# A change to a kernel

A Trainium2 kernel in Tile. Each change is traced through the code before it is run; then its result is given, and at the end why.

## The inputs

From the reference program:

~~~python
D_MODEL = 1024
BATCH = 1
SEQ = 256
DEPTH = 2
GRID_W = 64
CTX_LEN = 256
N_MIXERS = 3
N_CONV_LAYERS = (DEPTH + 2) // N_MIXERS
N_RET_LAYERS = (DEPTH + 1) // N_MIXERS
N_ATT_LAYERS = DEPTH // N_MIXERS
CONV_WIDTH = 31
RET_HEADS = 4
RET_QK_DIM = D_MODEL // RET_HEADS
RET_V_DIM = 2 * D_MODEL // RET_HEADS
RET_CHUNK = 128
ATT_Q_HEADS = 16
ATT_KV_HEADS = 4
ATT_HEAD_DIM = 64
ATT_WINDOW = 128
ATT_BLOCK = 128
FFN_HIDDEN = -(-8 * D_MODEL // (3 * 256)) * 256
ROPE_BASE = 10000.0
NORM_EPS = 1e-6
NEG_INF = -1e30
kernel_name = 'hybrid_conv_retention_swa_dit'
_drawn_inputs = setup_inputs
def setup_inputs(seed: int = 0) -> dict:
    key = jax.random.key(seed)
    ks = iter(jax.random.split(key, 32))
    nrm = lambda shape, scale: jax.random.normal(next(ks), shape, jnp.float32) * scale
    D = D_MODEL
    ret_proj = 2 * RET_HEADS * RET_QK_DIM + 2 * RET_HEADS * RET_V_DIM
    att_proj = (ATT_Q_HEADS + 2 * ATT_KV_HEADS) * ATT_HEAD_DIM
    gam = 1.0 - np.exp(np.linspace(np.log(1.0 / 32), np.log(1.0 / 512), RET_HEADS))
    dec_logit = jnp.asarray(np.log(gam / (1.0 - gam)), jnp.float32)
    return {
        'x': nrm((BATCH, SEQ, D), 1.0),
        'c': nrm((BATCH, D), 1.0),
        'ctx': nrm((BATCH, CTX_LEN, D), 1.0),
        'c_ctx': nrm((D,), 1.0),
        'ada_w': nrm((DEPTH, D, 6 * D), 0.5 * D ** -0.5),
        'ada_b': nrm((DEPTH, 6 * D), 0.01),
        'norm_mix': 1.0 + nrm((DEPTH, D), 0.02),
        'norm_ffn': 1.0 + nrm((DEPTH, D), 0.02),
        'conv_w1': nrm((N_CONV_LAYERS, D, 2 * D), D ** -0.5),
        'conv_b1': nrm((N_CONV_LAYERS, 2 * D), 0.01),
        'conv_dw': nrm((N_CONV_LAYERS, CONV_WIDTH, D), CONV_WIDTH ** -0.5),
        'conv_dw_b': nrm((N_CONV_LAYERS, D), 0.01),
        'conv_norm': 1.0 + nrm((N_CONV_LAYERS, D), 0.02),
        'conv_w2': nrm((N_CONV_LAYERS, D, D), D ** -0.5),
        'ret_w_in': nrm((N_RET_LAYERS, D, ret_proj), D ** -0.5),
        'ret_decay_f': dec_logit[None] + nrm((N_RET_LAYERS, RET_HEADS), 0.1),
        'ret_decay_b': dec_logit[None] + nrm((N_RET_LAYERS, RET_HEADS), 0.1),
        'ret_w_out': nrm((N_RET_LAYERS, RET_HEADS * RET_V_DIM, D), (RET_HEADS * RET_V_DIM) ** -0.5),
        'att_w_qkv': nrm((N_ATT_LAYERS, D, att_proj), D ** -0.5),
        'att_q_norm': 1.0 + nrm((N_ATT_LAYERS, ATT_HEAD_DIM), 0.02),
        'att_k_norm': 1.0 + nrm((N_ATT_LAYERS, ATT_HEAD_DIM), 0.02),
        'att_sink': nrm((N_ATT_LAYERS, ATT_Q_HEADS), 0.5),
        'att_w_o': nrm((N_ATT_LAYERS, ATT_Q_HEADS * ATT_HEAD_DIM, D), (ATT_Q_HEADS * ATT_HEAD_DIM) ** -0.5),
        'ffn_w_gu': nrm((DEPTH, D, 2 * FFN_HIDDEN), D ** -0.5),
        'ffn_w_down': nrm((DEPTH, FFN_HIDDEN, D), FFN_HIDDEN ** -0.5),
    }
def setup_inputs(seed=0):
    import zlib
    import numpy as np
    out = dict(_drawn_inputs(seed))
    spreads = {}
    factors = {'ada_b': 3.517,
     'norm_mix': 6.812,
     'norm_ffn': 6.538,
     'conv_b1': 8.0,
     'conv_dw_b': 8.0,
     'conv_norm': 8.0}
    for name, (base, spread) in spreads.items():
        noise = np.random.default_rng([zlib.crc32(name.encode()), seed]).standard_normal(out[name].shape)
        drawn = base * np.exp(spread * noise) if base else spread * noise
        out[name] = jnp.asarray(drawn.astype(out[name].dtype))
    for name, factor in factors.items():
        out[name] = (out[name] * factor).astype(out[name].dtype)
    return out
~~~

## The kernel

This version passes the check below. Parts that the changes do not touch are left out, as marked.

~~~python
from contextlib import ExitStack
import numpy as np
import concourse.bass as bass
from concourse import mybir
from concourse._compat import with_exitstack
F32 = mybir.dt.float32
F32R = mybir.dt.float32r
I32 = mybir.dt.int32
AF = mybir.ActivationFunctionType
ALU = mybir.AluOpType
PSUM = bass.MemoryType.PSUM
P = 128
D = 1024
KC = D // P
TOK = 256
TAPS = 31
PAD = TAPS // 2
HID = 2816
HC = HID // P
HEADS = 4
DK = 256
DV = 512
EPS = 1e-6
CST_W = 292
_SM = {}
_o = 0
for _n, _w in (("cT", 256), ("ab", 96), ("ng", 32), ("b1", 16), ("dw", KC * TAPS), ("dwb", 8),
               ("cn", 8), ("dec", 8)):
    _SM[_n] = (_o, _o + _w)
    _o += _w
SMALL_W = _o
ADA_PAIRS = [(f, 8 + f) for f in range(8)]
ADA_PAIRS += [(16 + 2 * i, 17 + 2 * i) for i in range(4)]
ADA_PAIRS += [(24 + f, 32 + f) for f in range(8)]
ADA_ROWS = (2, 4, 6, 8, 9, 17, 18, 19)
ADA_PE = [i for i in range(20) if i not in ADA_ROWS]
ROWS_AT = [(0, 2), (1, 1), (1, 1), (1, 1), (1, 1), (1, 1), (1, 1), (1, 1)]
K_PAIRS = 2
GROUPS = [0, 3, 3, 3, 3, 3, 6, 5]
POOL = [7, 7, 7, 7, 7, 7, 5, 4]
MAXG = 6
LATE = (5, 6, 7)
GLU_DVE = (7,)
TURN = [9, 1, 1, 2, 3, 9, 1, 5]
LO_AT = [18, 18, 20, 22]
W1_AHEAD = 3
CUT = 7
LO_DVE = (2, 3, 4, 5, 6, 7)
MEAN_AT = 4
Z4 = 2
WSPLIT = 4
K4 = 5
YW = TOK + 2 * PAD
W2_AT = 3
ADA_Z4 = (15, 16)
Z4_STEP = 9
PACC = 2
W2_FILL = 7
GATE_AT = 2
ADA_AUX = (10, 14, 17)
ADA_K4 = (11, 13, 14)
T2 = 5
CROW_AT = (5, 6)
GU_POOL = (0, 1)
W2_ENG = (1, 1)
CTX_AT = ((1, 3), (1, 4), (1, 6), (1, 7))
HD1 = 3
QK_POOL = (0, 1)
CTX1_AT = ((1, 2), (1, 3))
PIN_SPLIT = 1
V_POOL = 1
FFN_AT = (3, 3, 4, 2, 2)
OUT_W = 256
T3_W2 = (3, 4, 6, 7)
T3_DN = (2, 3, 4, 5)
@with_exitstack
def trunk_kernel(ctx: ExitStack, tc, x_in, ctx_in, cond, small, consts, rope, dist, ada, adas, adat,
                 w1a, w1b, dwd, w2, gu0, dn0, dn0l, wqk, wv, wg, wo, gu1, dn1, out):
    nc = tc.nc
    cp = ctx.enter_context(tc.tile_pool(name="cp", bufs=1))
    wp = ctx.enter_context(tc.tile_pool(name="wp", bufs=3))
    pA = ctx.enter_context(tc.tile_pool(name="pA", bufs=1))
    sp = ctx.enter_context(tc.tile_pool(name="sp", bufs=2))
    ps = ctx.enter_context(tc.tile_pool(name="ps", bufs=1, space=PSUM))
    pss = ExitStack()
    psa = pss.enter_context(tc.tile_pool(name="psa", bufs=1, space=PSUM))
    acc_pool = [psa, 4]
    cvs = ExitStack()
    cv = cvs.enter_context(tc.tile_pool(name="cv", bufs=1))
    def acc(name):
        return acc_pool[0].tile([P, 512], F32, tag="acc", name=name, bufs=acc_pool[1])
    def aux(name):
        return ps.tile([P, 512], F32, tag="aux", name=name, bufs=2)
    one = cp.tile([P, 1], F32, name="one")
    nc.gpsimd.memset(one, 1.0)
    tabl = cp.tile([P, 1], F32, name="tabl")
    nc.scalar.activation(tabl, one, AF.Silu)
    junk0 = cv.tile([P, 4, 2 * YW], F32, tag="z4", name="junk0", bufs=Z4).rearrange("p q t -> p (q t)")
    nc.scalar.dma_start(junk0[0:1, 0:2 * D], cond)
    sm = cp.tile([P, SMALL_W], F32, name="sm")
    nc.scalar.dma_start(sm, small)
    cst = cp.tile([P, CST_W], F32, name="cst")
    nc.scalar.dma_start(cst, consts)
    ident = cst[:, 0:128]
    sel = cst[:, 128:130]
    neg_mean0 = cst[:, 130:258]
    mean32 = cst[:, 258:290]
    sel2 = cst[:, 290:292]
    def smc(n):
        a, b = _SM[n]
        return sm[:, a:b]
    res = cp.tile([P, 4, D], F32, name="res")
    def load_tokens(src, t0):
        for t in range(2):
            nc.sync.dma_start(res[:, t0 + t, :], src[t * P:(t + 1) * P, :])
    crow0 = cv.tile([P, 4, 2 * YW], F32, tag="z4", name="crow0", bufs=Z4)
    crow0 = crow0.rearrange("p q t -> p (q t)")[:, 0:2 * D]
    for q in range(4):
        pc = aux("crow")
        for j in range(4):
            tc.keep_in_program_order(nc.tensor.matmul(pc[32 * j:32 * j + 32, :], one[0:1, :].to_broadcast([1, 32]),
                                 junk0[0:1, 512 * q:512 * q + 512], start=True, stop=True))
        nc.scalar.activation(crow0[:, 512 * q:512 * q + 512], pc, AF.Silu)
    load_tokens(x_in, 0)
    mods = [cp.tile([P, 48, 2], F32, name=f"mods{l}") for l in range(2)]
    modA = [[cp.tile([P, KC, 2], F32, name=f"modA{l}{j}") for j in range(2)] for l in range(2)]
    ab = smc("ab").rearrange("p (l c) -> p l c", l=2)
    ng = smc("ng").rearrange("p (l c) -> p l c", l=4)
    csil = cp.tile([P, KC, 32], F32, name="csil")
    nc.scalar.activation(csil.rearrange("p k c -> p (k c)"), smc("cT"), AF.Silu)
    pin = tc.keep_in_program_order
    def load(src, n=2048, name="w", also=lambda i: None):
        raw = wp.tile([P, 2048], F32, tag="raw", name="raw_" + name)
        also(nc.sync.dma_start(raw[:, :n], src))
        return raw
    def split_hi(raw, n, name, also=lambda i: None):
        out_ = []
        for c in range(0, n, 1024):
            m = min(1024, n - c)
            hi = wp.tile([P, 1024], F32R, tag="wh", name="wh_" + name, bufs=WSPLIT)
            lo = wp.tile([P, 1024], F32R, tag="wl", name="wl_" + name, bufs=WSPLIT)
            also(nc.scalar.activation(hi[:, :m], raw[:, c:c + m], AF.Copy))
            out_.append((hi, lo))
        return out_
    def split_lo(raw, n, parts, eng=None, also=lambda i: None):
        for i, (hi, lo) in enumerate(parts):
            c = 1024 * i
            m = min(1024, n - c)
            also((eng or nc.vector).tensor_tensor(lo[:, :m], raw[:, c:c + m], hi[:, :m].bitcast(F32), op=ALU.subtract))
    def weights(src, n=2048, name="w", also=lambda i: None, eng=None):
        raw = load(src, n, name)
        parts = split_hi(raw, n, name, also)
        split_lo(raw, n, parts, eng, also)
        return parts
    def weights_into(hi, lo, src, name, also=lambda i: None):
        raw = load(src, 2048, name)
        parts = [(hi[:, c:c + 1024], lo[:, c:c + 1024]) for c in (0, 1024)]
        for i, (a, b) in enumerate(parts):
            also(nc.scalar.activation(a, raw[:, 1024 * i:1024 * i + 1024], AF.Copy))
        split_lo(raw, 2048, parts, nc.gpsimd, also)
        return parts
    def kview(ws, width):
        per_ = 1024 // width
        def at(k, c=slice(0, None)):
            w = ws[k // per_]
            o = (k % per_) * width
            stop = width if c.stop is None else c.stop
            return w[0][:, o + c.start:o + stop], w[1][:, o + c.start:o + stop]
        return at
    def mm3(o, a, b, first, last, also=lambda i: None):
        also(nc.tensor.matmul(o, a[0], b[0], start=first, stop=False))
        also(nc.tensor.matmul(o, a[0], b[1], start=False, stop=False))
        also(nc.tensor.matmul(o, a[1], b[0], start=False, stop=last))
    def rsqrt(a, y, shape, also=lambda i: None):
        i1 = sp.tile(shape, I32, tag="rs_i", name="rs_i")
        nh = sp.tile(shape, F32, tag="rs_h", name="rs_h")
        tt = sp.tile(shape, F32, tag="rs_t", name="rs_t")
        also(nc.vector.tensor_scalar(i1, a.bitcast(I32), 1, None, op0=ALU.arith_shift_right))
        also(nc.vector.tensor_scalar(y.bitcast(I32), i1, -1.0, 1597463007.0, op0=ALU.mult, op1=ALU.add))
        also(nc.vector.tensor_scalar(nh, a, -0.5, None, op0=ALU.mult))
        for _ in range(3):
            also(nc.vector.tensor_tensor(tt, y, y, op=ALU.mult))
            also(nc.vector.tensor_tensor(tt, tt, nh, op=ALU.mult))
            also(nc.vector.scalar_tensor_tensor(y, tt, 1.5, y, op0=ALU.add, op1=ALU.mult))
    late_raw = []
    def ada_load(i, also=lambda i: None):
        if i in ADA_K4:
            raw = [sp.tile([P, 1024], F32, tag="k4", name=f"raw_ada{i}", bufs=K4) for _ in range(2)]
            for hf in range(2):
                also(nc.sync.dma_start(raw[hf], ada[ADA_PE.index(i), :, 1024 * hf:1024 * hf + 1024]))
        else:
            if late_raw:
                r = late_raw[0].tile([P, 2048], F32, tag="rawt", name=f"raw_ada{i}", bufs=2)
                also(nc.sync.dma_start(r, ada[ADA_PE.index(i)]))
            else:
                r = load(ada[ADA_PE.index(i)], name=f"ada{i}", also=also)
            raw = [r[:, 0:1024], r[:, 1024:2048]]
        return [r.rearrange("p (k c) -> p k c", c=256) for r in raw]
    def ada_sums(i, raw=None, get=aux, also=lambda i: None):
        raw = ada_load(i) if raw is None else raw
        pa = get(f"ada{i}")
        for k in range(KC):
            j = k % 4
            also(nc.tensor.matmul(pa[32 * j:32 * j + 32, 0:256], csil[:, k, :], raw[k // 4][:, j, :],
                                  start=(k < 4), stop=(k >= 4)))
        return pa
    def ada_rows(i, pa, also=lambda i: None):
        sb = sp.tile([P, 256], F32, tag="adasb", name="adasb", bufs=3)
        also(nc.scalar.activation(sb, pa[:, 0:256], AF.Copy))
        return sb
    def ada_cols(i, pa, sb, also=lambda i: None):
        for h in range(2):
            also(nc.tensor.matmul(pa[:, 256 + 2 * h:258 + 2 * h], sb[:, 128 * h:128 * h + 128], sel,
                                  start=True, stop=True))
    def ada_mods(i, pa, also=lambda i: None):
        for h in range(2):
            c = ADA_PAIRS[i][h]
            also(nc.scalar.activation(mods[0][:, c, :], pa[:, 256 + 2 * h:258 + 2 * h], AF.Identity,
                                      bias=ab[:, 0, c:c + 1]))
    def ada_block(i, raw=None):
        pa = ada_sums(i, raw)
        ada_cols(i, pa, ada_rows(i, pa))
        ada_mods(i, pa)
    def mod_scale(l, j, f0=0, f1=KC):
        c = 8 if j == 0 else 32
        g = ng[:, 2 * l + j, f0:f1].unsqueeze(2).to_broadcast([P, f1 - f0, 2])
        return nc.vector.scalar_tensor_tensor(modA[l][j][:, f0:f1, :], mods[l][:, c + f0:c + f1, :], 1.0, g,
                                              op0=ALU.add, op1=ALU.mult)
    def mod_AB(l, j, f, s):
        c = (0 if j == 0 else 24) + f
        return modA[l][j][:, f, s:s + 1], mods[l][:, c, s:s + 1]
    dr = ctx.enter_context(tc.tile_pool(name="dr", bufs=1, space=bass.MemoryType.DRAM))
    gate_rows = {}
    def gate_to_rows(l, j, also=lambda i: None):
        c = 16 if j == 0 else 40
        pt = aux(f"gr{l}{j}")
        cs = sp.tile([P, 2, KC], F32, tag="gcs", name="gcs")
        also(nc.scalar.activation(cs, mods[l][:, c:c + KC, :].rearrange("p c s -> p s c"), AF.Copy))
        also(nc.tensor.transpose(pt[0:16, 0:P], cs.rearrange("p s c -> p (s c)"), ident))
        sb = sp.tile([16, P], F32, tag="grow", name="grow")
        also(nc.scalar.activation(sb, pt[0:16, 0:P], AF.Copy))
        d = dr.tile([2, D], F32, name=f"grd{l}{j}")
        nc.sync.dma_start(d.rearrange("s (c p) -> (s c) p", p=P), sb)
        gate_rows[l, j] = d
    def gate_bc(l, j, s):
        g = sp.tile([P, D], F32, tag="k4", name=f"gate{l}{j}{s}", bufs=K4)
        nc.sync.dma_start(g, gate_rows[l, j][s:s + 1, :].to_broadcast([P, D]))
        return g
    def normed(tiles, xt=None, also=lambda i: None):
        n = len(tiles)
        outs = [xt[:, i, :] if xt is not None else sp.tile([P, D], F32, tag="k4", name="xn", bufs=K4)
                for i in range(n)]
        ss = sp.tile([P, n], F32, tag="ss", name="ss")
        for i, t in enumerate(tiles):
            also(nc.scalar.activation(outs[i], res[:, t, :], AF.Square, accum_out=ss[:, i:i + 1]))
        a = sp.tile([P, n], F32, tag="rs_a", name="rs_a")
        rstd = sp.tile([P, n], F32, tag="rstd", name="rstd")
# ... lines 258 to 262 left out
    def new_act(pool, name):
        return (pool.tile([P, KC, 512], F32R, tag="ah", name="ah_" + name),
                pool.tile([P, KC, 512], F32R, tag="al", name="al_" + name))
    def t2(name):
        return sp.tile([P, 512], F32, tag="t2", name=name, bufs=T2)
    def split_to(hi, lo, t, also=lambda i: None):
        also(nc.vector.tensor_copy(hi, t))
        also(nc.vector.tensor_tensor(lo, t, hi.bitcast(F32), op=ALU.subtract))
    def norm(l, j, s, tiles, h, c0):
        norm_T(l, j, s, normed(tiles), h, c0)
    def norm_T(l, j, s, xs, h, c0, also=lambda i: None):
        for _ in norm_parts(l, j, s, xs, h, c0, also):
            pass
    def norm_parts(l, j, s, xs, h, c0, also=lambda i: None, also_split=lambda i: None):
        w = P * len(xs)
        fb = 512 // w
        for f0 in range(0, KC, fb):
# ... lines 280 to 284 left out
            for fi in range(fb):
                A, B = mod_AB(l, j, f0 + fi, s)
# ... lines 287 to 289 left out
    def residual(t, n, pacc, gate, also=lambda i: None, c=None, w=512):
        c = 512 * n if c is None else c
        tmp = t2("rtmp")[:, 0:w]
        sl, o = slice(c, c + w), c - 512 * n
        also(nc.vector.tensor_tensor(tmp, pacc[:, o:o + w], gate[:, sl], op=ALU.mult))
        also(nc.vector.tensor_tensor(res[:, t, sl], res[:, t, sl], tmp, op=ALU.add))
    h = new_act(pA, "h0")
    load_tokens(ctx_in, 2)
    xn4 = cv.tile([P, 4, D], F32, tag="big", name="xn4")
    w1r, w1br, ada0 = {}, {}, {}
    def start_load(i):
        if i in ADA_ROWS:
            ada0[i] = [sp.tile([P, D], F32, tag="k4", name=f"raw_ada{i}", bufs=K4) for _ in range(2)]
            for c in range(2):
                pin(nc.sync.dma_start(ada0[i][c], adas[ADA_ROWS.index(i), :, D * c:D * c + D]))
        else:
            ada0[i] = ada_load(i, pin)
        if i < KC:
            w1r[i] = t2(f"raw_w1a{i}")
            pin(nc.sync.dma_start(w1r[i][:, 0:256 * K_PAIRS], w1a[i]))
    def w1_load(ch):
        if K_PAIRS <= ch < KC and ch not in w1br:
            w1br[ch] = load(w1b[ch - K_PAIRS], name=f"w1b{ch}", also=pin)
    def start_rows(f):
        for c in range(2):
            for s in range(2):
                pin(nc.vector.scalar_tensor_tensor(junk0[:, 0:D], ada0[f][c], 1.0, crow0[:, D * s:D * s + D],
                                                   op0=ALU.mult, op1=ALU.mult,
                                                   accum_out=mods[0][:, ADA_PAIRS[f][c], s:s + 1]))
                yield
        c0, c1 = ADA_PAIRS[f]
        m = mods[0][:, c0:c1 + 1:c1 - c0, :]
        bias = ab[:, 0, c0:c1 + 1:c1 - c0].unsqueeze(2).to_broadcast([P, 2, 2])
        pin(nc.vector.tensor_tensor(m, m, bias, op=ALU.add))
        yield
    xs = normed([0, 1], xn4[:, 0:2, :]) + normed([2, 3], xn4[:, 2:4, :])
    b1 = smc("b1")
    dw = smc("dw").rearrange("p (c t) -> p c t", c=KC)
    dwb = smc("dwb")
    cn = smc("cn")
    pa0 = [(acc(f"a{p}"), acc(f"g{p}")) for p in range(K_PAIRS)]
    w1a_w = {}
    def start_products(f, p):
        wh, wl = w1a_w[f]
        for g in range(2):
            c = slice(256 * p + 128 * g, 256 * p + 128 * g + 128)
            mm3(pa0[p][g], (wh[:, c], wl[:, c]), (h[0][:, f, :], h[1][:, f, :]), f == 0, f == KC - 1, pin)
    def start_sums(f):
        if f < KC and f not in ADA_ROWS:
            pa = ada_sums(f, ada0.pop(f), aux, pin)
            ada_mid0[f] = pa, ada_rows(f, pa, pin)
    def start_w(f):
        if f < KC:
            w1a_w[f] = split_hi(w1r[f], 256 * K_PAIRS, f"w1a{f}", pin)[0]
            split_lo(w1r[f], 256 * K_PAIRS, [w1a_w[f]], nc.gpsimd, pin)
    ada_mid0 = {}
    for n in range(3):
        start_load(n)
    start_sums(0)
    gens = {f: start_rows(f) for f in ADA_ROWS if f < 10}
    rows = [f for f in ADA_ROWS if f < 10 for _ in range(4)]
    def piece(n):
        for _ in range(min(n, len(rows))):
            next(gens[rows.pop(0)])
    for f in range(KC + 1):
        if f + 3 < KC:
            start_load(f + 3)
        elif f + 3 == KC:
            start_load(KC)
            w1_load(K_PAIRS)
            start_load(KC + 1)
            w1_load(K_PAIRS + 1)
        if f < KC:
            pt = aux("tr_start")
            for i in range(4):
                pin(nc.tensor.transpose(pt[:, P * i:P * i + P], xs[i][:, P * f:P * f + P], ident))
            if f == 1:
                start_products(0, 0)
            if f not in ADA_ROWS:
                ada_cols(f, *ada_mid0[f], pin)
                ada_mods(f, ada_mid0[f][0], pin)
            else:
                for _ in gens[f]:
                    pass
            pin(mod_scale(0, 0, f, f + 1))
            piece(ROWS_AT[f][0])
            t = t2("tmod")
            for s in range(2):
                A, B = mod_AB(0, 0, f, s)
                pin(nc.scalar.activation(t[:, TOK * s:TOK * s + TOK], pt[:, TOK * s:TOK * s + TOK], AF.Identity,
                                         scale=A, bias=B))
            if f == 0:
                start_w(0)
            split_to(h[0][:, f, :], h[1][:, f, :], t, pin)
            piece(ROWS_AT[f][1])
        if f > 1:
            start_products(f - 1, 0)
        start_sums(f + 1)
        start_w(f + 1)
        if f:
            start_products(f - 1, 1)
    yc = cv.tile([P, KC, 512], F32, tag="big", name="yc")
    def glu_gate(ch, pg):
        sg = cv.tile([P, 512], F32, tag="sg", name="sg", bufs=1)
        pin(nc.scalar.activation(sg, pg, AF.Sigmoid, bias=b1[:, KC + ch:KC + ch + 1]))
        return sg.rearrange("p (s t) -> p s t", s=2)
    def glu(ch, pa, sg):
        y = cv.tile([P, 2, YW], F32, tag="y", name="y", bufs=4)
        nc.gpsimd.memset(y[:, :, 0:PAD], 0.0)
        nc.gpsimd.memset(y[:, :, PAD + TOK:], 0.0)
        yv = y[:, :, PAD:PAD + TOK]
        av = pa.rearrange("p (s t) -> p s t", s=2)
        if ch in GLU_DVE:
            pin(nc.vector.scalar_tensor_tensor(yv, av, b1[:, ch:ch + 1], sg, op0=ALU.add, op1=ALU.mult))
        else:
            pin(nc.scalar.activation(yv, av, AF.Identity, bias=b1[:, ch:ch + 1]))
            pin(nc.gpsimd.tensor_tensor(yv, yv, sg, op=ALU.mult))
        return y
    def bounce_out(ch, y):
        yd = dr.tile([4, 32, 2 * YW], F32, name=f"yd{ch}")
        pin(nc.sync.dma_start(yd.rearrange("q c t -> (q c) t"), y.rearrange("p s t -> p (s t)")))
        return yd
    def bounce_in(ch, yd):
        n = GROUPS[ch]
        dg = cv.tile([P, MAXG, 4, 32], F32, tag="dg", name="dg", bufs=2)
        pin(nc.sync.dma_start(dg[:, :n], dwd[:, ch, :n]))
        z4 = cv.tile([P, 4, 2 * YW], F32, tag="z4", name="z4", bufs=Z4)
        w = 2 * YW - 3
        for s in range(4):
            pin(nc.sync.dma_start(z4[32 * s:32 * s + 32, :, 0:w], yd[:, :, s:s + w].rearrange("q c t -> c q t")))
        return z4, dg
    def dwconv_pe(ch, zd):
        cb = psa.tile([P, 512], F32, tag="cv", name=f"cv{ch}", bufs=2)
        n = GROUPS[ch]
        for g in range(n):
            z4, dg = zd
            for q in range(4):
                m = z4[:, q, :].rearrange("p (s t) -> p s t", s=2)[:, :, 4 * g:4 * g + TOK]
                pin(nc.tensor.matmul(cb[32 * q:32 * q + 32, :], dg[:, g, q, :], m,
                                     start=(g == 0), stop=(g == n - 1)))
        return cb
    def tap(ch, y, j):
        return y[:, :, j:j + TOK], dw[:, ch, j:j + 1]
    def dwconv_pool(ch, y, negm0):
        pacc = cv.tile([P, 2, TOK], F32, tag="pacc", name="pacc", bufs=PACC)
        a, w = tap(ch, y, TAPS - 1)
        pin(nc.scalar.activation(pacc, a, AF.Identity, scale=w, bias=dwb[:, ch:ch + 1]))
        for j in range(TAPS - POOL[ch], TAPS - 1):
            a, w = tap(ch, y, j)
            pr = cv.tile([P, 2, TOK], F32, tag="pr", name="pr", bufs=2)
            pin(nc.scalar.activation(pr, a, AF.Copy, scale=w))
            pin(nc.gpsimd.tensor_tensor(pacc, pacc, pr, op=ALU.add))
            if j == TAPS - POOL[ch] + 1:
                yield pacc
        if negm0 is not None:
            pin(nc.gpsimd.tensor_tensor(pacc, pacc, negm0.rearrange("p (s t) -> p s t", s=2), op=ALU.add))
        yield pacc
    def dwconv_dve(ch, y, pacc, cb, j0=0, j1=TAPS):
        late = ch in LATE
        dst = lacc[ch] if late else cb
        cacc = dst.rearrange("p (s t) -> p s t", s=2)
        b = 4 * GROUPS[ch]
        e = TAPS - POOL[ch]
        for j in range(max(b, j0), min(e, j1)):
            a, w = tap(ch, y, j)
            if j == b and (late or b == 0):
                pin(nc.vector.tensor_scalar(cacc, a, w, None, op0=ALU.mult))
            else:
                d = pacc if j >= b + TURN[ch] and (j - b) % 2 else cacc
                pin(nc.vector.scalar_tensor_tensor(d, a, w, d, op0=ALU.mult, op1=ALU.add))
        if j1 >= e:
            o = yc[:, ch, :].rearrange("p (s t) -> p s t", s=2)
            pin(nc.vector.tensor_tensor(o, pacc, cacc, op=ALU.add))
            if late:
                pin(nc.vector.tensor_tensor(o, o, cb.rearrange("p (s t) -> p s t", s=2), op=ALU.add))
    todo = [i for i in range(15, 20) if i not in ADA_ROWS]
    ada_raws = {}
    ada_mid = {}
    def begin(i):
        ada_mid[i] = ada_sums(i, ada_raws.pop(i), aux if i in ADA_AUX else acc, pin)
    def evict(i):
        ada_mid[i] = ada_mid[i], ada_rows(i, ada_mid[i], pin)
    def cols(i):
        ada_cols(i, *ada_mid[i], pin)
    def finish(i):
        ada_mods(i, ada_mid.pop(i)[0], pin)
    def fill_next():
        while len(ada_mid) > (1 if todo else 0):
            i = min(ada_mid)
            cols(i)
            finish(i)
        if todo:
            i = todo.pop(0)
            if i not in ada_raws:
                ada_raws[i] = ada_load(i, pin)
            begin(i)
            evict(i)
    pst = aux("stats")
    sqs = {}
    def square(ch):
        sqs[ch] = cv.tile([P, 512], F32, tag="sq", name="sq", bufs=2)
        pin(nc.scalar.activation(sqs[ch], yc[:, ch, :], AF.Square))
    def stats(ch):
        for i, src in enumerate((yc[:, ch, :], sqs.pop(ch))):
            q = 2 * (ch % 2) + i
            pin(nc.tensor.matmul(pst[32 * q:32 * q + 32, :], mean32, src, start=(ch < 2), stop=(ch >= KC - 2)))
    ys, zs4, cbs = {}, {}, {}
    def pair_half(ch, g, dst, w):
        c = slice(128 * g, 128 * g + 128)
        for k in range(KC):
            mm3(dst, w(k, c), (h[0][:, k, :], h[1][:, k, :]), k == 0, k == KC - 1, pin)
    def provisional_mean():
        pm = aux("mean0")
        pin(nc.tensor.matmul(pm, neg_mean0, yc[:, 0, :], start=True, stop=True))
        negm0 = t2("negm0")
        pin(nc.scalar.activation(negm0, pm, AF.Copy))
        return negm0
    def centre(c):
        pin(nc.gpsimd.tensor_tensor(yc[:, c, :], yc[:, c, :], negm0, op=ALU.add))
    w2r = {}
    w2p = {}
    def split_w2(n, i, eng=None, also=lambda i: None):
        raw = w2r[n, i]
        w2p[n, i] = split_hi(raw, 2048, f"w2_{n}{i}", also)
        split_lo(raw, 2048, w2p[n, i], eng, also)
    w1w = {}
    def w1_hi(ch):
        w1_load(ch)
        raw = w1br[ch]
        w1w[ch] = (raw, split_hi(raw, 2048, f"w1b{ch}", pin))
    def w1_lo(ch):
        raw, parts = w1w[ch]
        split_lo(raw, 2048, parts, nc.vector if ch in LO_DVE else nc.gpsimd, pin)
        w1w[ch] = kview(parts, 256)
    paccs = {}
    negm0 = None
    lacc = {}
    w1_hi(K_PAIRS)
    w1_lo(K_PAIRS)
    piece(len(rows))
    for f in (8, 9):
        for _ in gens[f]:
            pass
    sgs = [glu_gate(p, pa0[p][1]) if p == 0 else None for p in range(K_PAIRS)]
    for step in range(KC + 2):
        c = step - 2
        if step < KC:
# ... lines 537 to 539 left out
            else:
                pa, pg = acc(f"a{step}"), acc(f"g{step}")
                pair_half(step, 1, pg, w1w[step])
                sg = glu_gate(step, pg)
        if step == KC - 1:
            stats(0)
            stats(1)
            for i in LATE:
                lacc[i] = acc(f"lacc{i}")
        if c >= 0:
            if step == KC:
# ... lines 551 to 585 left out
            w1_hi(nxt)
        if step < KC:
            zs4[step] = None
            if GROUPS[step]:
                zs4[step] = bounce_in(step, bounce_out(step, ys[step]))
        if step == KC - 3:
            for i in (10, 11):
                ada_raws[i] = ada_load(i, pin)
            for i in range(2):
                w2r[0, i] = load(w2[0, i], name=f"w2_0{i}", also=pin)
        if step == KC - 1:
            for i, tag in ((12, "ah"), (13, "al")):
                t = pA.tile([P, 2048], F32, tag=tag, name=f"raw_ada{i}")
                pin(nc.sync.dma_start(t, ada[ADA_PE.index(i)]))
                ada_raws[i] = [t[:, 1024 * hf:1024 * hf + 1024].rearrange("p (k c) -> p k c", c=256) for hf in range(2)]
            ada_raws[14] = ada_load(14, pin)
        if step == Z4_STEP:
            for i in ADA_Z4:
                t = cv.tile([P, 4, 2 * YW], F32, tag="z4", name=f"raw_ada{i}", bufs=Z4).rearrange("p q t -> p (q t)")
                pin(nc.sync.dma_start(t[:, 0:2048], ada[ADA_PE.index(i)]))
                ada_raws[i] = [t[:, 1024 * hf:1024 * hf + 1024].rearrange("p (k c) -> p k c", c=256) for hf in range(2)]
            crow1 = [sp.tile([P, D], F32, tag="k4", name="crow1", bufs=K4) for s in range(2)]
            for s in range(2):
                pin(nc.sync.dma_start(crow1[s], cond[0:1, D * s:D * s + D].to_broadcast([P, D])))
        if 0 <= step - 1 < KC:
            parts = pool7 if step == KC else dwconv_pool(step - 1, ys[step - 1], negm0)
            for paccs[step - 1] in parts:
                pass
        if c >= 0:
            start = cut if step == KC - 1 else 0
            if nxt:
                dwconv_dve(c, ys[c], paccs[c], cbs[c], 0, LO_AT[c])
                w1_lo(nxt)
                start = LO_AT[c]
            dwconv_dve(c, ys.pop(c), paccs.pop(c), cbs.pop(c), start)
        elif nxt:
            w1_lo(nxt)
        if step == MEAN_AT + 1:
            for i in range(MEAN_AT - 1):
                centre(i)
        if MEAN_AT < step < KC:
            i = 2 * (step - MEAN_AT - 1)
            square(i)
            if step < KC - 1:
                square(i + 1)
        if step >= KC:
            if step == KC:
                finish(10)
                square(KC - 3)
                square(KC - 2)
                split_w2(0, 0, nc.gpsimd, pin)
            if step > KC:
                square(KC - 1)
    stats(KC - 1)
    srow = t2("srow")
    pin(nc.scalar.activation(srow, pst, AF.Copy))
    finish(11)
    evict(12)
    ptk = aux("stats_t")
    for t in range(4):
        pin(nc.tensor.matmul(ptk[:, 2 * t:2 * t + 2], srow[:, P * t:P * t + P], sel2, start=True, stop=True))
    pmd = aux("mean_bc")
    for q in range(4):
        pin(nc.tensor.matmul(pmd[32 * q:32 * q + 32, :], sel2[:, 0:1].to_broadcast([P, 32]), srow, start=True, stop=True))
    mb = cv.tile([P, 512], F32, tag="sq", name="mb", bufs=2)
    begin(13)
    cols(12)
    pin(nc.scalar.activation(mb, pmd, AF.Copy))
    evict(13)
    finish(12)
    for ch in range(KC):
        pin(nc.gpsimd.tensor_tensor(yc[:, ch, :], yc[:, ch, :], mb, op=ALU.subtract))
    st = cv.tile([P, 4, 2], F32, name="st")
    nc.vector.tensor_copy(st.rearrange("p t i -> p (t i)"), ptk[:, 0:8])
    md, vv = st[:, :, 0], st[:, :, 1]
    def token_row(cols, name):
        pb = aux(name)
        for t in range(4):
            pin(nc.tensor.matmul(pb[:, P * t:P * t + P], cols[:, t:t + 1].to_broadcast([P, P]), ident,
                                 start=True, stop=True))
        return pb
    mq = cv.tile([P, 4], F32, name="mq")
    va = cv.tile([P, 4], F32, name="va")
    rn = cv.tile([P, 4], F32, name="rn")
    nc.vector.tensor_tensor(mq, md, md, op=ALU.mult)
    nc.vector.scalar_tensor_tensor(va, vv, EPS, mq, op0=ALU.add, op1=ALU.subtract)
    rsqrt(va, rn, [P, 4])
    prs = token_row(rn, "rstd_bc")
    cols(13)
    finish(13)
    begin(14)
    evict(14)
    z = new_act(pA, "z")
    zts = {}
    def z_norm(ch):
        zts[ch] = t2("zt")
        pin(nc.vector.tensor_tensor(zts[ch], yc[:, ch, :], prs, op=ALU.mult))
    z_norm(0)
    for ch in range(KC):
        if ch + 1 < KC:
            z_norm(ch + 1)
        zs = t2("zs")
        nc.scalar.activation(zs, zts[ch], AF.Silu, scale=cn[:, ch:ch + 1])
        split_to(z[0][:, ch, :], z[1][:, ch, :], zs, pin)
        if ch == W2_AT:
            split_w2(0, 1, None, pin)
        if ch in CROW_AT:
            c = crow1[CROW_AT.index(ch)]
            pin(nc.scalar.activation(c, c, AF.Silu))
    cvs.close()
    pss.close()
    acc_pool[:] = [ctx.enter_context(tc.tile_pool(name="psb", bufs=1, space=PSUM)), 6]
    pB = ctx.enter_context(tc.tile_pool(name="pB", bufs=1))
    for i in range(2):
        w2r[1, i] = load(w2[1, i], name=f"w2_1{i}")
    late_raws = {17: load(adas[ADA_ROWS.index(17)], name="ada17", also=pin)}
    ads = ExitStack()
    ad = ads.enter_context(tc.tile_pool(name="ad", bufs=1))
    late_raw.append(ad)
    crow = ad.tile([P, 2, D], F32, name="crow")
    junk = ad.tile([P, D], F32, name="junk")
    for i in ADA_ROWS:
        if i > 17:
            late_raws[i] = ad.tile([P, 2048], F32, tag="rawt", name=f"raw_ada{i}", bufs=2)
            pin(nc.sync.dma_start(late_raws[i], adas[ADA_ROWS.index(i)]))
    def ada_next(i):
        l, c0 = (0, 40 + 2 * i) if i < 4 else (1, 2 * (i - 4))
        raw = ad.tile([P, 2048], F32, tag="rawt", name=f"raw_adat{i}", bufs=2)
        nc.sync.dma_start(raw, adat[i])
        raw = raw.rearrange("p (c k) -> p c k", c=2)
        both = l == 0 or c0 < 2 * KC
        for c in range(2):
            for s in range(2 if both else 1):
                pin(nc.vector.scalar_tensor_tensor(junk, raw[:, c, :], 1.0, crow[:, s, :], op0=ALU.mult, op1=ALU.mult,
                                                   accum_out=mods[l][:, c0 + c, s:s + 1]))
        for s in range(2 if both else 1):
            m = mods[l][:, c0:c0 + 2, s]
            pin(nc.vector.tensor_tensor(m, m, ab[:, l, c0:c0 + 2], op=ALU.add))
    def late_rows(i):
        raw = late_raws[i]
        c0, c1 = ADA_PAIRS[i]
        for c in range(2):
            for s in range(2):
                pin(nc.vector.scalar_tensor_tensor(junk, raw[:, D * c:D * c + D], 1.0, crow1[s], op0=ALU.mult, op1=ALU.mult,
                                                   accum_out=mods[0][:, (c0, c1)[c], s:s + 1]))
        m = mods[0][:, c0:c1 + 1:c1 - c0, :]
        bias = ab[:, 0, c0:c1 + 1:c1 - c0].unsqueeze(2).to_broadcast([P, 2, 2])
        pin(nc.vector.tensor_tensor(m, m, bias, op=ALU.add))
    adr = list(range(28))
    def fill_rows(n):
        for _ in range(min(n, len(adr))):
            ada_next(adr.pop(0))
    for n in range(2):
        pw = [acc(f"w2_{n}{t}") for t in range(4)]
        if n == 0:
            for i in late_raws:
                late_rows(i)
        if n:
            split_w2(n, 0, W2_ENG[0] and nc.gpsimd)
            split_w2(n, 1, W2_ENG[1] and nc.gpsimd)
            for s in range(2):
                nc.gpsimd.tensor_copy(crow[:, s, :], crow1[s])
        w = kview(w2p[n, 0] + w2p[n, 1], 512)
        order = ([(t, k) for k in range(KC) for t in range(4)] if n == 0
                 else [(t, k) for t in range(4) for k in range(KC)])
        for t, k in order:
            tk = slice(P * t, P * t + P)
            last = pin if n and t > 1 else (lambda i: None)
            mm3(pw[t], (z[0][:, k, tk], z[1][:, k, tk]), w(k), k == 0, k == KC - 1, last)
            if k == KC - 1:
                residual(t, n, pw[t], gates[t // 2], last)
            if (n, t, k) == (0, 3, GATE_AT):
                gate_to_rows(0, 0, pin)
                gates = [gate_bc(0, 0, 0), gate_bc(0, 0, 1)]
            if (t == 3 and k < W2_FILL) if n == 0 else (k == KC - 1 and t < 2):
                fill_next()
            if n and (t, k) == (1, KC - 1):
                while todo:
                    fill_next()
                fill_next()
                mod_scale(0, 1)
                h = new_act(pB, "h0f")
                x0 = normed([0, 1], None, pin)
            if n and t == 3:
                if k == 0:
                    parts = norm_parts(0, 1, 0, x0, h, 0, pin)
                if k in T3_W2:
                    next(parts)
    x1 = normed([2, 3], None, pin)
    nc.gpsimd.memset(mods[1], 0.0)
    gates = None
    def gu_products(j, w, pa, pb, c0, c1, parts=None):
        for g, dst in enumerate((pa, pb)):
            c = slice(128 * g, 128 * g + 128)
            for k in range(KC):
                mm3(dst[:, c0:c1], w(k, c), (h[0][:, k, c0:c1], h[1][:, k, c0:c1]), k == 0, k == KC - 1,
                    pin if parts else lambda i: None)
                if parts and (g, k) in CTX_AT:
                    next(parts)
    early = []
    groups = [(0, 8), (8, 8), (16, 6)]
    for gi, (j0, gn) in enumerate(groups):
        hid = new_act(pA, f"hid{gi}")
        for j in range(j0, j0 + gn):
            if j > 1:
                fill_rows(-(-len(adr) // max(1, 20 - j)))
            w = kview(weights(gu0[j], name=f"gu0_{j}", eng=nc.gpsimd if j in GU_POOL else None), 256)
            pa, pb = acc(f"fa{j}"), acc(f"fb{j}")
            early.append((j, w, pa, pb))
            if j == 0:
                gu_products(*early[0], 0, 256)
                continue
            if j == 1:
                gu_products(*early[1], 0, 256, norm_parts(0, 1, 1, x1, h, TOK, pin))
                for e in early:
                    gu_products(*e, 256, 512)
            else:
                gu_products(*early[0], 0, 512)
            for j, w, pa, pb in early:
                sa = t2("sa")
                nc.scalar.activation(sa, pa, AF.Silu)
                t = t2("hidt")
# ... lines 808 to 814 left out
        if not last:
            for n in range(2):
                pw = [acc(f"dn{gi}{n}{t}") for t in range(4)]
                for kh in range(2):
                    w = kview(weights(dn0[4 * gi + 2 * n + kh], name=f"dn0_{gi}{n}{kh}"), 512)
# ... lines 820 to 826 left out
        else:
            for n in range(2):
                pw = [acc(f"dnl{n}{t}") for t in range(4)]
                w = kview(sum((weights(dn0l[n, i], n=1024, name=f"dn0_l{n}{i}") for i in range(3)), []), 512)
                order = ([(t, k) for k in range(gn) for t in range(4)] if n == 0
                         else [(t, k) for t in range(4) for k in range(gn)])
                for t, k in order:
# ... lines 834 to 838 left out
                    if n and (t, k) == (1, gn - 1):
                        assert not adr
                        ads.close()
                        mod_scale(1, 0)
                        h = new_act(pB, "h1")
# ... lines 844 to 853 left out
    rt = ctx.enter_context(tc.tile_pool(name="rt", bufs=1))
    Wd = pA.tile([P, HEADS, 4, TOK], F32, tag="al", name="Wd")
    dec = smc("dec")
    lg = rt.tile([P, 8], F32, name="lg")
    def decay_logs():
        t8 = [rt.tile([P, 8], F32, name=f"t8_{i}") for i in range(4)]
# ... lines 860 to 872 left out
    def decay_tables():
        dt = []
        for i in range(2):
            d = sp.tile([P, 2, 512], F32, tag="k4", name="dist", bufs=K4)
# ... lines 877 to 894 left out
    def hs(k, t):
        tk = slice(P * t, P * t + P)
        return (h[0][:, k, tk], h[1][:, k, tk])
    def proj_half(dsts, w, kh, parts=None):
        for t, dst, c in dsts:
            for k in range(4):
                kk = 4 * kh + k
                mm3(dst, hs(kk, t), w(k, c), kk == 0, kk == KC - 1, pin if parts else lambda i: None)
                if parts and (t, k) in CTX1_AT:
                    next(parts)
    def proj(src, name, dsts, eng=None):
        for kh in range(2):
            proj_half(dsts, kview(weights(src[kh], name=f"{name}{kh}", eng=eng), 512), kh)
    def rope_q(pq, also=lambda i: None):
        qn = sp.tile([P, 2, 512], F32, tag="k4", name="qn", bufs=K4)
        for t in range(2):
            u = t2("ru")
            v5 = pq[t].rearrange("p (b r i) -> p b r i", b=4, r=2)
            u5 = u.rearrange("p (b r i) -> p b r i", b=4, r=2)
            s5 = rp[:, t, 1, :].rearrange("p (b r i) -> p b r i", b=4, r=2)
            for r in range(2):
                also(nc.vector.tensor_tensor(u5[:, :, r, :], v5[:, :, 1 - r, :], s5[:, :, r, :], op=ALU.mult))
            nc.vector.tensor_tensor(qn[:, t, :], pq[t], rp[:, t, 0, :], op=ALU.mult)
            nc.gpsimd.tensor_tensor(qn[:, t, :], qn[:, t, :], u, op=ALU.add)
        return qn
    oT = None
    gate = None
    for hd in range(HEADS):
        pq = [acc(f"qk{hd}{t}") for t in range(2)]
        pk = [acc(f"kc{hd}{t}") for t in range(2)]
        allc, kc_ = slice(0, 512), slice(256, 512)
        qk_x = [(t, pq[t], allc) for t in range(2)]
# ... lines 927 to 946 left out
        if hd == 0:
            decay_tables()
        pv_ = [acc(f"v{hd}{t}") for t in range(4)]
        proj(wv[hd], f"v{hd}", [(t, pv_[t], allc) for t in range(4)], nc.gpsimd if hd < V_POOL else None)
        vh_ = rt.tile([P, 4, DV], F32R, tag="vh", name="vh")
        vl_ = rt.tile([P, 4, DV], F32R, tag="vl", name="vl")
# ... lines 953 to 955 left out
        qT = [rt.tile([P, 2, TOK], F32R, tag=f"qT{i}", name="qT") for i in range(2)]
        kT = [rt.tile([P, 2, 2, TOK], F32R, tag=f"kT{i}", name="kT") for i in range(2)]
# ... lines 958 to 967 left out
        Ph = sp.tile([P, 4, TOK], F32R, tag="k4", name="Ph", bufs=K4)
        Pl = sp.tile([P, 4, TOK], F32R, tag="k4", name="Pl", bufs=K4)
        for s in range(2):
# ... lines 971 to 978 left out
            split_to(Ph[:, 2 * s:2 * s + 2, :], Pl[:, 2 * s:2 * s + 2, :], pt_)
        pg_ = [acc(f"g{hd}{t}") for t in range(2)]
        proj(wg[hd], f"g{hd}", [(t, pg_[t], allc) for t in range(2)])
        sg_ = sp.tile([P, 2, DV], F32, tag="k4", name="sgt", bufs=K4)
        for t in range(2):
            nc.scalar.activation(sg_[:, t, :], pg_[t], AF.Silu)
        if hd % 2 == 0:
            o4 = pA.tile([P, KC, 512], F32R, tag="ah", name="oT").rearrange("p k (b t) -> p b k t", b=2)
            oT = [o4[:, 0], o4[:, 1]]
        fin = hd == HEADS - 1
        keep = pin if fin else (lambda i: i)
        po = [acc(f"o{hd}{t}") for t in range(2)]
        for t in range(2):
            tk = slice(P * t, P * t + P)
            for m in range(4):
                mm3(po[t], (Ph[:, m, tk], Pl[:, m, tk]), (vh_[:, m, :], vl_[:, m, :]), m == 0, m == 3, keep)
        for t in range(2):
            ss = sp.tile([P, 1], F32, tag="ss", name="ss")
            keep(nc.scalar.activation(t2("junk"), po[t], AF.Square, accum_out=ss))
            a2 = sp.tile([P, 1], F32, tag="rs_a", name="rs_a")
            rstd = sp.tile([P, 1], F32, tag="rstd", name="rstd")
# ... lines 1000 to 1002 left out
        def o_split(t):
            pt = aux(f"oT{hd}{t}").rearrange("p (d t) -> p d t", d=4)
            for d in range(4):
                keep(nc.tensor.transpose(pt[:, d, :], sg_[:, t, P * d:P * d + P], ident))
            k0 = 4 * (hd % 2)
            dst = [o[:, k0:k0 + 4, P * t:P * t + P] for o in oT]
            keep(nc.scalar.activation(dst[0], pt, AF.Copy))
            keep(nc.vector.tensor_tensor(dst[1], pt, dst[0].bitcast(F32), op=ALU.subtract))
        def w_out(t, n, kh, k0=0, k1=4):
            tk = slice(P * t, P * t + P)
            for k in range(k0, k1):
                kk = 4 * kh + k
                mm3(pw[t][n], (oT[0][:, kk, tk], oT[1][:, kk, tk]), w[n, kh](k), kk == 0, kk == 7, keep)
            if kh == 1 and k1 == 4:
                residual(t, n, pw[t][n], gate, keep)
        if hd % 2 == 1:
            if gate is None:
                gate = gate_bc(1, 0, 0)
            pw = [[acc(f"wo{hd}{n}{t}") for n in range(2)] for t in range(2)]
        w = {}
        def w_load(n, kh):
            src, name = wo[hd // 2, n, kh], f"wo{hd}{n}{kh}"
            if fin and (n, kh) == (0, 1):
                p = weights_into(*[rt.tile([P, 2048], F32R, tag=v, name=name + v) for v in ("vh", "vl")], src, name, keep)
            else:
                p = weights(src, name=name, also=keep if kh else (lambda i: None), eng=nc.gpsimd if fin and not kh else None)
            w[n, kh] = kview(p, 512)
# ... lines 1030 to 1046 left out
        else:
# ... lines 1048 to 1061 left out
            g0 = weights_into(*[t.rearrange("p (k c) -> p k c", c=2048)[:, i] for t in
                                (pA.tile([P, 4096], F32R, tag="al", name="gu1_0"),) for i in range(2)], gu1[0, 0], "gu1_00", pin)
# ... lines 1064 to 1069 left out
    gate = gate_bc(1, 1, 0)
    py = [[acc(f"y{t}{n}") for n in range(2)] for t in range(2)]
    NB = HC // 2
    hids = {}
    def up_w(j):
        h4 = rt.tile([P, 2, 2, TOK], F32R, tag=f"kT{j % 2}", name="hidT")
        hids[j] = [h4[:, 0], h4[:, 1]]
        if j == 0:
            p = g0
        elif j == 1:
            p = weights(gu1[1, 0], name="gu1_10", eng=nc.gpsimd)
            p += weights_into(*[rt.tile([P, 2048], F32R, tag=v, name="gu1_11" + v) for v in ("vh", "vl")], gu1[1, 1], "gu1_11")
        else:
            p = weights(gu1[j, 0], name=f"gu1_{j}0") + weights(gu1[j, 1], name=f"gu1_{j}1")
        return kview(p, 512)
    def up_products(j, w, t, also=lambda i: None, between=None):
        pu = acc(f"u{j}{t}")
        for kk in range(KC):
            mm3(pu, hs(kk, t), w(kk), kk == 0, kk == KC - 1, also)
            for f in (between or {}).get(kk, ()):
                f()
        sa = t2("sa1")[:, 0:256]
        nc.scalar.activation(sa, pu[:, 0:256], AF.Silu)
        hn = t2("hn")[:, 0:256]
        nc.vector.tensor_tensor(hn, sa, pu[:, 256:512], op=ALU.mult)
        return hn
    def up_hidden(j, tiles, hns, also=lambda i: None):
        n = len(tiles)
        pt = aux(f"hT{j}").rearrange("p (d t) -> p d t", d=2)[:, :, 0:P * n]
        for i, hn in enumerate(hns):
            for d in range(2):
                also(nc.tensor.transpose(pt[:, d, P * i:P * i + P], hn[:, P * d:P * d + P], ident))
        dst = [a[:, :, P * tiles[0]:P * tiles[0] + P * n] for a in hids[j]]
        nc.scalar.activation(dst[0], pt, AF.Copy)
        nc.vector.tensor_tensor(dst[1], pt, dst[0].bitcast(F32), op=ALU.subtract)
    def up(j, w, tiles):
        up_hidden(j, tiles, [up_products(j, w, t) for t in tiles])
    def down(j, also=lambda i: None):
        hid = hids.pop(j)
        w = kview(weights(dn1[j], name=f"dn1_{j}"), 1024)
        for t in range(2):
            tk = slice(P * t, P * t + P)
            for n in range(2):
                c = slice(512 * n, 512 * n + 512)
                for k in range(2):
                    mm3(py[t][n], (hid[0][:, k, tk], hid[1][:, k, tk]), w(k, c),
                        j == 0 and k == 0, j == NB - 1 and k == 1, also)
                if j == NB - 1:
                    finish_out(t, n)
    def finish_out(t, n):
        w = OUT_W if t and n else 512
        for c in range(512 * n, 512 * n + 512, w):
            residual(t, n, py[t][n], gate, pin, c, w)
            pin(nc.sync.dma_start(out[P * t:P * t + P, c:c + w], res[:, t, c:c + w]))
# ... lines 1124 to 1130 left out
    for k in FFN_AT[1:3]:
        todo.setdefault(k, []).append(lambda: next(parts))
    hn[1, 0] = up_products(1, uw[1], 0, pin, todo)
    hn[0, 1] = up_products(0, uw[0], 1, pin, {FFN_AT[3]: [lambda: up_hidden(1, [0], [hn[1, 0]], pin)]})
# ... lines 1135 to 1139 left out
        for tiles in ([0], [1]) if j == NB - 1 else ([0, 1],):
# ... lines 1141 to 1143 left out
_OUTS = [((TOK, D), "float32")]
def _blk(w, kc, cols):
    return np.ascontiguousarray(w.reshape(kc, P, cols).transpose(1, 0, 2)).reshape(P, kc * cols)
def _chunks_t(v):
    a = v.reshape(v.shape[:-1] + (v.shape[-1] // P, P))
    return np.moveaxis(a, -1, 0)
def _shape_constants():
# ... lines 1151 to 1165 left out
    CC = np.concatenate([np.cos(ar), np.cos(ar), np.cos(ac), np.cos(ac)], 1)
    SS = np.concatenate([-np.sin(ar), np.sin(ar), -np.sin(ac), np.sin(ac)], 1)
# ... lines 1168 to 1175 left out
def kernel(**inputs):
# ... lines 1177 to 1185 left out
    def put(n, a):
        s, e = _SM[n]
        small[:, s:e] = a.reshape(P, e - s)
# ... lines 1189 to 1203 left out
    at = np.concatenate([i["ada_w"][0][:, 40 * P:], i["ada_w"][1]], 1)
# ... lines 1205 to 1214 left out
    def nblk(w, kb, n):
        K, N = w.shape
        a = w.reshape(K // (P * kb), kb, P, N // n, n).transpose(3, 0, 2, 1, 4)
        return np.ascontiguousarray(a).reshape(N // n, K // (P * kb), P, kb * n)
# ... lines 1219 to 1236 left out
    cst, rope, dist = _shape_constants()
    vals = dict(x=i["x"][0], ctx=i["ctx"][0], cond=cond, small=small, consts=cst, rope=rope, dist=dist, ada=ada, adas=adas, adat=adat,
                w1a=w1a, w1b=w1b, dwd=dwd, w2=w2, gu0=gu0, dn0=dn0, dn0l=dn0l, wqk=wqk, wv=wv, wg=wg, wo=wo, gu1=gu1, dn1=dn1)
    nc = _bacc.Bacc("TRN2", target_bir_lowering=False, num_devices=1)
    arrays, args = {}, []
    for name, a in vals.items():
        a = np.ascontiguousarray(a)
        arrays[f"in_{name}_dram"] = a
        args.append(nc.dram_tensor(f"in_{name}_dram", a.shape, mybir.dt.from_np(a.dtype), kind="ExternalInput").ap())
    for j, (shape, dtype) in enumerate(_OUTS):
        dt = mybir.dt.from_np(np.dtype(dtype))
        args.append(nc.dram_tensor(f"out_{j}_dram", shape, dt, kind="ExternalOutput").ap())
# ... lines 1249 to 1253 left out
~~~

## The check

Each version is built for the chip and then run in the instruction-level simulator with its race detector on. The run must end, and the outputs must be finite and agree with the reference within bounds. A version can fail by a data race, a semaphore race, a deadlock, NaN or inf, wrong values, a read of memory that it has not written, or a refusal by the build. The simulator fills memory that was never written with NaN and refuses most reads of bytes that still belong to an earlier tile. Tile gives a tile its slot at its first write; tiles of one tag take their slots in the order in which the code first writes them, while other ready work may be reordered; a deadlock over slots is found when the kernel is built.

## Change 1, to the kernel above

~~~diff
--- before.py
+++ after.py
@@ -84,11 +84,16 @@
     ps = ctx.enter_context(tc.tile_pool(name="ps", bufs=1, space=PSUM))
     pss = ExitStack()
     psa = pss.enter_context(tc.tile_pool(name="psa", bufs=1, space=PSUM))
-    acc_pool = [psa, 4]
+    late_ps = []
+    turn = [0]
     cvs = ExitStack()
     cv = cvs.enter_context(tc.tile_pool(name="cv", bufs=1))
     def acc(name):
-        return acc_pool[0].tile([P, 512], F32, tag="acc", name=name, bufs=acc_pool[1])
+        if late_ps:
+            turn[0] += 1
+            if turn[0] % 6 in (1, 2):
+                return late_ps[0].tile([P, 512], F32, tag="acc2", name=name, bufs=2)
+        return ps.tile([P, 512], F32, tag="acc", name=name, bufs=4)
     def aux(name):
         return ps.tile([P, 512], F32, tag="aux", name=name, bufs=2)
     one = cp.tile([P, 1], F32, name="one")
@@ -694,7 +699,7 @@
             pin(nc.scalar.activation(c, c, AF.Silu))
     cvs.close()
     pss.close()
-    acc_pool[:] = [ctx.enter_context(tc.tile_pool(name="psb", bufs=1, space=PSUM)), 6]
+    late_ps.append(ctx.enter_context(tc.tile_pool(name="psb", bufs=1, space=PSUM)))
     pB = ctx.enter_context(tc.tile_pool(name="pB", bufs=1))
     for i in range(2):
         w2r[1, i] = load(w2[1, i], name=f"w2_1{i}")
~~~

### Trace

1. Hunks in order.
 - `acc_pool = [psa, 4]` becomes `late_ps = []` and `turn = [0]`.
 - `acc()` now takes tag "acc" from pool `ps` with 4 slots for the whole kernel. Once `late_ps` is filled, it counts calls and sends those with `turn[0] % 6 in (1, 2)` to tag "acc2" with 2 slots.
 - After `pss.close()`, `psb` is appended to `late_ps` instead of becoming a 6-slot "acc" pool.

2. Do the banks fit? Each [P, 512] F32 tile is one 2 KiB bank, and the Trainium skill's PSUM page gives 8 banks per partition. Early: `ps` has aux 2 + acc 4, and `psa` keeps tag "cv" with 2, total 8. Late: `ps` 6 + acc2 2, total 8. It fits, with `psb` taking over the two banks of "cv".

3. Is the early phase altered? Four "acc" slots served it before and four serve it now. `a0,g0,a1,g1`, `lacc` and the ada sums take the same slots in the same order, so nothing new arises there.

4. Does the crossover hold? The early "acc" tiles are read by `finish(12)`, `finish(13)` and the `lacc` adds before the close, so their slots come free. The "cv" banks are last read in `dwconv_dve`, also earlier. New turns 1-4 are `w2_00..03`: turns 1, 2 use acc2 and 3, 4 use acc. `todo` starts as [15, 16], neither in `ADA_AUX`, so `begin(15)` and `begin(16)` take turns 5 and 6, both acc. acc then holds exactly 4, and the second w2 pass (turns 7-10) waits for residuals issued earlier in the code.

5. Layer 0 FFN. `fa0,fb0` are turns 11, 12 (acc); `fa1,fb1` are 13, 14 (acc2), live beside the first pair through `early`. The acc slots not taken by turns 9, 10 serve 11, 12. Later pairs rotate with a short life. Group 0 uses 16 calls and its down products 8 (turns 11-34); group 1 uses 24 more, to 58; group 2 uses 12 + 8, to 78. Each tile waits for roughly the tile six calls earlier, already consumed. This stretch closes.

6. What differs from one 6-slot tag? There, any freed slot served the next tile, so a long-lived tile merely shrank the supply. Now a call is bound to its class. The question is which tiles outlive six calls.

7. The candidate is `py = [[acc(f"y{t}{n}") for n in range(2)] for t in range(2)]`: four tiles, started with `j == 0 and k == 0`, stopped with `j == NB - 1 and k == 1`, read only by `finish_out`. Between them run `pu = acc(f"u{j}{t}")` calls, two per j, NB = 11, so 22 calls visiting every residue. With a single tag, 4 + 2 worked. With two classes, the u tiles need at least one slot free in each, so `py` must hold exactly one acc2 and three acc.

8. Where does `py` fall? Four consecutive turns starting at residue s hold this many acc2 tiles: s=0: 2, 1: 2, 2: 1, 3: 0, 4: 1, 5: 2. Only an even, nonzero s (2 or 4) survives.

9. Counting to s: the printed calls give 78 before retention. Each head makes pq 2, pk 2, v 4, g 2, o 2 = 12, and the odd heads add pw 4, so 56 in all. `py` then begins at turn 135, residue 3: residues 3, 4, 5, 0, all in acc. Some lines of the head loop are unprinted and could add acc calls. An equal number per head over four heads keeps the total even, so s stays odd, which gives 0 or 2 acc2 tiles, never 1.

10. Following it through at s = 3: u turns 139, 140 use acc2, 141-144 acc, 145, 146 acc2, 147-150 acc. `hids` lives in tags `kT{j % 2}`, and those tiles sit in pool `rt` with one slot, so up j+2 cannot store its hidden tile before `down(j)` has read hid j. Thus `down(0)` writes all four `py` tiles early, filling acc. A later u tile in acc, such as turn 147, waits for a `py` release. That release needs `down(10)`, which needs the hidden values of later u tiles. This is a cycle. For s = 1 or 5, acc2 is full and the same cycle runs through the turns of residue 1 and 2.

11. Other hazards: operands, shapes and dtypes of the new tiles match the old ones, and each accumulator still starts with `start=True` in its own bank. No unwritten read appears.

12. Forecast: the certain fault is the slot cycle in the final FFN, where four lasting `py` accumulators fill one class while rotating u tiles still demand it. It would be found when the kernel is built, as a deadlock. The remaining doubt is an odd number of unprinted one-off `acc` calls.

Verdict before the run: it deadlocks (chance of passing: 8 in 100).

### Result

The version deadlocked.

~~~text
DeadlockException: Deadlock detected!
Tile u20_7379 (needed by I-7380, InstMatmult from kernel.py::176) is waiting for a slot of tag 'acc' of pool 'ps' (bufs=4); all of that tag's slots are held by y00_7140, y01_7141, y10_7142, y11_7143.
Tile wh_dn1_1_7446 (needed by I-7448, InstActivation from kernel.py::147) is waiting for a slot of tag 'wh' of pool 'wp' (bufs=4); all of that tag's slots are held by wh_gu1_20_7361, wh_gu1_20_7364, wh_gu1_21_7371, wh_gu1_21_7374.
Tile raw_dn1_2_7564 (needed by I-7565, InstDMACopy from kernel.py::139) is waiting for a slot of tag 'raw' of pool 'wp' (bufs=3); all of that tag's slots are held by raw_dn1_1_7444, raw_gu1_30_7479, raw_gu1_31_7489.
If the tiles on a line above must be live at the same time, raise bufs= for their tag or give some of them another tag.
  line 1254, in kernel: with _tile.TileContext(nc, schedule_with_timeline_sim=True) as tc:
~~~

## Trying a fix

Step 10 found this cycle. The message's first line has `u20` waiting for tag 'acc' (bufs=4), held by `y00`, `y01`, `y10`, `y11`. The u tiles must rotate only through the other class, 'acc2', which gives them two slots, as the single tag did beside `py`.

~~~diff
--- before.py
+++ after.py
@@ -1089,5 +1089,5 @@
         return kview(p, 512)
     def up_products(j, w, t, also=lambda i: None, between=None):
-        pu = acc(f"u{j}{t}")
+        pu = late_ps[0].tile([P, 512], F32, tag="acc2", name=f"u{j}{t}", bufs=2)
         for kk in range(KC):
             mm3(pu, hs(kk, t), w(kk), kk == 0, kk == KC - 1, also)
~~~

The message shows all four `py` tiles in 'acc', and earlier calls keep their turns, so 'acc2' is free for the u tiles. Each u tile is read by `activation` and `tensor_tensor` right after its products, before a later one needs its slot. The bank total stays 6 + 2 = 8. The new risk is that `u01` and `u11` now wait for `u00` and `u10`; those reads need no later product, so the risk is small. Chance of passing: 90 in 100.

The patched version passed the check.

The run confirms that two "acc2" slots for the u tiles break the cycle; the patched version was not run on a chip. It cures the fault. The u tiles give up the `turn` rotation, so no u tile can use "acc" before `py` fills it. "must rotate only" is too strong: three `py` tiles in "acc" and one in "acc2" would also serve. The `py` line could name its class; it still depends on the call count.

## Why change 1 failed

The deciding rule comes from the new code: `if turn[0] % 6 in (1, 2):` binds a tile to its class when it is requested, and a slot freed in one class cannot serve the other. Before the change, the late pool's 6 slots under one tag protected the `py` and `pu` lines: any slot that the long-lived tiles left free served the next u tile.

On a chip. The build stops while the instructions are being ordered, so no program exists and nothing reaches a chip.

The trace in hindsight. The cause reached is the real one. Steps 8 to 10 decided it. The recount agrees: 78 + 56 = 134 printed calls come before `py`.

Step 10 gives turn 147 only as an example of a blocked u tile. Counting the u calls from 139, two per j, the blocked `u20` is the fifth, turn 143.

Step 9 rested on left-out lines of the head loop. The message settles that doubt, because residue 3 is the only start that puts all four `py` tiles in "acc". The trace named no second fault, and the patched version showed none.

To carry over. When one rotating tag is split into classes chosen by a call counter, find the tiles that stay live across many calls, compute which class each lands in, and check that every class still has a slot for the short-lived tiles bound to it.
